# A change to a kernel

A Trainium2 kernel in Tile for eight cores. Each change is traced through the code before it is run; then its result is given, and at the end why.

## The inputs

From the reference program:

~~~python
D_MODEL = 1024
BATCH = 1
SEQ = 512
DEPTH = 2
D_MIX = D_MODEL
D_S5 = D_MIX // 2
S5_GROUP = 16
S5_GROUPS = D_S5 // S5_GROUP
S5_STATE = 64
DT_MIN = 0.001
DT_MAX = 0.1
D_GLA = D_MIX - D_S5
GLA_HEADS = 4
GLA_DV = D_GLA // GLA_HEADS
GLA_DK = GLA_DV // 2
GLA_KDIM = GLA_HEADS * GLA_DK
GLA_GATE_RANK = 16
GLA_GATE_NORM = 16.0
GLA_CHUNK = 64
D_IN = D_S5 + 2 * GLA_KDIM + 2 * D_GLA + GLA_GATE_RANK
D_FF = 256 * (-(-(8 * D_MODEL) // (3 * 256)))
EPS = 1e-6
kernel_name = "hymba_s5_gla_hybrid_trunk"
_drawn_inputs = setup_float32
def setup_float32(seed: int = 0) -> dict:
    key = jax.random.key(0)
    ks = jax.random.split(key, 22)
    n_idx = jnp.arange(S5_STATE, dtype=jnp.float32)
    lam_im = jnp.broadcast_to(jnp.pi * n_idx, (DEPTH, S5_GROUPS, S5_STATE))
    return {
        'x': _normal(ks[0], (BATCH, SEQ, D_MODEL), 1.0),
        'norm_mix': 1.0 + _normal(ks[1], (DEPTH, D_MODEL), 0.02),
        'w_in': _normal(ks[2], (DEPTH, D_MODEL, D_IN), D_MODEL ** -0.5),
        's5_lam_re': -0.5 + _normal(ks[3], (DEPTH, S5_GROUPS, S5_STATE), 0.01),
        's5_lam_im': lam_im + _normal(ks[4], (DEPTH, S5_GROUPS, S5_STATE), 0.01),
        's5_b_re': _normal(ks[5], (DEPTH, S5_GROUPS, S5_STATE, S5_GROUP), (2 * S5_GROUP) ** -0.5),
        's5_b_im': _normal(ks[6], (DEPTH, S5_GROUPS, S5_STATE, S5_GROUP), (2 * S5_GROUP) ** -0.5),
        's5_c_re': _normal(ks[7], (DEPTH, S5_GROUPS, S5_GROUP, S5_STATE), S5_STATE ** -0.5),
        's5_c_im': _normal(ks[8], (DEPTH, S5_GROUPS, S5_GROUP, S5_STATE), S5_STATE ** -0.5),
        's5_d': _normal(ks[9], (DEPTH, D_S5), 1.0),
        's5_log_step': jax.random.uniform(ks[10], (DEPTH, S5_GROUPS), jnp.float32,
                                          minval=math.log(DT_MIN), maxval=math.log(DT_MAX)),
        's5_w_glu': _normal(ks[11], (DEPTH, D_S5, D_S5), D_S5 ** -0.5),
        's5_b_glu': _normal(ks[12], (DEPTH, D_S5), 0.02),
        's5_out_norm': 1.0 + _normal(ks[13], (DEPTH, D_S5), 0.02),
        'gla_w_gate': _normal(ks[14], (DEPTH, GLA_GATE_RANK, GLA_KDIM), GLA_GATE_RANK ** -0.5),
        'gla_b_gate': _normal(ks[15], (DEPTH, GLA_KDIM), 0.1),
        'gla_out_norm': 1.0 + _normal(ks[16], (DEPTH, D_GLA), 0.02),
        'w_out': _normal(ks[17], (DEPTH, D_MIX, D_MODEL), D_MIX ** -0.5),
        'norm_ffn': 1.0 + _normal(ks[18], (DEPTH, D_MODEL), 0.02),
        'w_ffn_in': _normal(ks[19], (DEPTH, D_MODEL, 2 * D_FF), D_MODEL ** -0.5),
        'w_ffn_out': _normal(ks[20], (DEPTH, D_FF, D_MODEL), D_FF ** -0.5),
        'norm_final': 1.0 + _normal(ks[21], (D_MODEL,), 0.02),
    }
def setup_float32(seed=0):
    import zlib
    import numpy as np
    out = dict(_drawn_inputs(seed))
    spreads = {}
    factors = {'s5_lam_re': 8.0,
     's5_b_glu': 7.353,
     's5_out_norm': 3.119,
     'gla_out_norm': 5.718,
     'norm_ffn': 3.112,
     'norm_final': 2.749}
    for name, (base, spread) in spreads.items():
        noise = np.random.default_rng([zlib.crc32(name.encode()), seed]).standard_normal(out[name].shape)
        drawn = base * np.exp(spread * noise) if base else spread * noise
        out[name] = __import__('jax').numpy.asarray(drawn.astype(out[name].dtype))
    for name, factor in factors.items():
        out[name] = (out[name] * factor).astype(out[name].dtype)
    return out
def setup_inputs():
    return {k: jnp.asarray(v).astype(jnp.bfloat16) for k, v in setup_float32(0).items()}
~~~

## The kernel

This version passes the check below. Parts that the changes do not touch are left out, as marked.

~~~python
import heapq
import math
from concourse import mybir
import concourse.bass as bass
from concourse.masks import make_identity
A = mybir.ActivationFunctionType
O = mybir.AluOpType
BF = mybir.dt.bfloat16
F32 = mybir.dt.float32
GROUPS = [list(range(8))]
NL = 2
NH = 2
TB = 512 // NH
TR = TB // 8
L = 8
NC = TB // L
# ... lines 17 to 23 stand in the diff
    ax = ("core_a", "core_b", "hbm")
    return {
        "s5_lam_re": (None, ax, None),
        "s5_lam_im": (None, ax, None),
        "s5_b_re": (None, ax, None, None),
        "s5_b_im": (None, ax, None, None),
        "s5_c_re": (None, ax, None, None),
        "s5_c_im": (None, ax, None, None),
        "s5_d": (None, ax),
# ... lines 33 to 37 left out
class Ev:
    def __init__(self):
        self.t, self.waiters = None, []
class Join:
    def __init__(self, *gens):
        self.gens = gens
# ... lines 44 to 46 left out
NOWAIT = "nowait"
LAT = 0.15
class Order:
    def __init__(self):
        self.free = {}
# ... lines 52 to 54 left out
    def note(self, eng, cost, lat=LAT):
        st = max(self.ready, self.free.get(eng, 0.0))
        self.free[eng] = st + cost
        self.last = st + cost
        self.end = max(self.end, st + cost + lat)
# ... lines 60 to 63 left out
    def set(self, ev):
        self.evs.append(ev)
    def run(self, *gens):
        for bias, g in gens:
            self.push(Node(g, None, bias), 0.0)
        while self.heap:
            _, _, node = heapq.heappop(self.heap)
# ... lines 71 to 76 left out
            for ev in self.evs:
                ev.t = self.end
                for wnode in ev.waiters:
                    self.push(wnode, max(wnode.t, ev.t))
# ... lines 81 to 88 left out
            elif isinstance(y, Join):
# ... lines 90 to 92 left out
            elif isinstance(y, Ev):
                if y.t is None:
                    node.t = self.end
                    y.waiters.append(node)
                else:
                    self.push(node, max(self.end, y.t))
            elif y is NOWAIT:
                self.push(node, self.last)
            else:
                self.push(node, self.end + (y or 0.0))
class Eng:
    def __init__(self, eng, name, order):
        self.eng, self.name, self.order, self.inst = eng, name, order, None
    def cost(self, fn, out, a, k):
        n = 1
# ... lines 108 to 114 stand in the diff
            return 0.26 + n * 1.25e-3, LAT
# ... lines 116 to 122 stand in the diff
            self.inst = fn(*a, **k)
            out = a[0] if a else k["out"]
            c, lat = self.cost(name, out, a, k)
            self.order.note(self.name, c, lat)
            return self.inst
        return call
class K:
    def __init__(self, tc, ins, out):
        self.tc, self.nc, self.ins, self.out = tc, tc.nc, ins, out
        nc = self.nc
        self.o = Order()
        self.v = Eng(nc.vector, "DVE", self.o)
# ... lines 135 to 140 stand in the diff
        return self.w.tile(shape, F32, name=name)[:]
    def after(self, inst, anchor):
        self.tc.add_manual_dep(inst.ins, anchor.ins.name,
                               mybir.DependencyInfo(mybir.DependencyClass.Sync, mybir.DependencyReason.DATA), reason="pace")
    def loads_first(self):
        nc, ins, w = self.nc, self.ins, self.w
        sp, ac = nc.sync, nc.scalar
        self.pid = nc.sync.partition_id()
        pid = self.pid
        self.xrow = w.tile([NH * TR, 1024], BF, name="xrow")
        for h in range(NH):
            sp.dma_start(out=self.xrow[h * TR:(h + 1) * TR], in_=ins["x"][0, bass.ds(pid * TR + h * TB, TR), :])
        def small(eng, name, shape, src, dt=BF):
            t = w.tile(shape, dt, name=name)
# ... lines 155 to 158 left out
        self.wffo = [w.tile([128, 3, 1024], BF, name=f"wffo{l}") for l in range(NL)]
        self.wffi, self.wout = [], []
        self.grow = w.tile([40, 128], BF, name="grow")
        ac.dma_start(out=self.grow[0:16], in_=ins["norm_mix"].rearrange("l (k p) -> (l k) p", p=128))
        self.lstep = small(ac, "lstep", [128, NL * 4], ins["s5_log_step"].rearrange("l g -> (l g)").unsqueeze(0).partition_broadcast(128))
        self.lamr = small(ac, "lamr", [128, NL, 2], ins["s5_lam_re"].rearrange("l (j g) p -> (g p) l j", j=2))
        self.lami = small(ac, "lami", [128, NL, 2], ins["s5_lam_im"].rearrange("l (j g) p -> (g p) l j", j=2))
        po = nc.gpsimd
        po.dma_start(out=self.grow[16:32], in_=ins["norm_ffn"].rearrange("l (k p) -> (l k) p", p=128))
        po.dma_start(out=self.grow[32:40], in_=ins["norm_final"].rearrange("(k p) -> k p", p=128))
        for _ in self.load_win(0):
            pass
        self.bpar = [small(po, f"b{n}", [128, NL * 2, 16], ins[f"s5_b_{n}"].rearrange("l (j g) p h -> (g p) (l j) h", j=2)) for n in ("re", "im")]
        self.cnat = [small(po, f"c{n}nat", [128, 64], ins[f"s5_c_{n}"].rearrange("l g h p -> (l g h) p")) for n in ("re", "im")]
# ... lines 173 to 195 left out
        yield self.nc.sync.dma_start(out=self.wglu[l][:], in_=self.ins["s5_w_glu"][l].rearrange("(p g) n -> p g n", g=4))
    def load_out(self, l):
        self.wout.append(self.w.tile([128, 8, 1024], BF, name="wout"))
# ... lines 199 to 202 left out
    def load_ffi(self, l):
        self.wffi.append(self.w.tile([128, 8, 704], BF, name="wffi"))
# ... lines 205 to 209 left out
    def load_ffo(self, l):
        for kt, (m0, mn) in enumerate(FFT):
            yield self.nc.sync.dma_start(out=self.wffo[l][0:mn, kt, :], in_=self.ins["w_ffn_out"][l, m0:m0 + mn, :])
    def paced(self, loads, cost, gap):
        for i in loads:
# ... lines 215 to 218 left out
            o.note("DMA", cost, 0.0)
            o.end = max(o.last - 2.0, o.ready - 2.0)
            yield gap
    def loader(self):
        yield self.evHT
        yield from self.paced(self.load_glu(0), 1.6, 0.0)
        yield from self.paced(self.load_out(0), 1.6, 0.0)
        yield from self.paced(self.load_ffi(0), 1.1, 0.4)
        yield from self.paced(self.load_ffo(0), 0.7, 0.4)
        yield from self.paced(self.load_win(1), 0.75, 1.0)
        yield from self.paced(self.load_glu(1), 1.6, 2.0)
        yield from self.paced(self.load_ffo(1), 0.7, 1.5)
        yield self.evrows
        yield from self.paced(self.load_out(1), 1.6, 2.0)
        yield self.evffn
        yield from self.paced(self.load_ffi(1), 1.1, 1.5)
    def consts(self):
# ... lines 236 to 246 left out
        NK = L + 1 + NC + 1
        self.kvec = w.tile([128, NK], F32, name="kvec")
        g.iota(self.kvec[:, 0:L + 1], pattern=[[1, L + 1]], base=0, channel_multiplier=0, allow_small_or_imprecise_dtypes=True)
        g.iota(self.kvec[:, L + 1:NK], pattern=[[L, NC + 1]], base=0, channel_multiplier=0, allow_small_or_imprecise_dtypes=True)
        Ep = w.tile([128, 2, 2, L, 64], BF, name="Ep")
# ... lines 252 to 262 left out
        self.mask = w.tile([128, NP, 128], mybir.dt.uint16, name="mask")
        self.rst = w.tile([64, TB], F32, name="rst")
# ... lines 265 to 267 left out
        for h in range(NH):
            t = w.tile([128, NP, 128], BF, name=f"scm{h}")
            v.memset(t[:], 0.0)
            self.scm.append(t)
            t = w.tile([128, NP, 2, 64], BF, name=f"vpad{h}")
            v.memset(t[:], 0.0)
            self.vpad.append(t)
        v.memset(Bp[:], 0.0)
        self.pads = []
        for l in range(NL):
            Hp = w.tile([128, 2, 2, L + 1, 64], BF, name=f"Hp{l}")
            g.memset(Hp[:], 0.0)
            self.pads.append((Hp, Ep, Bp))
        self.V = []
        for h in range(NH):
            self.V.append(w.tile([128, 4, NC + 1], F32, name=f"V{h}"))
        self.Sst = []
        for h in range(NH):
            self.Sst.append(w.tile([64, 2 * NP + 1, 64], F32, name=f"Sst{h}"))
        v.memset(self.V[0][:, :, 0:1], 0.0)
        v.memset(self.Sst[0][:, 0, :], 0.0)
        self.D0 = []
        for l in range(NL):
            d = self.f([128, 4, NC + 1], f"D0_{l}")
            g.memset(d[:, :, 0:1], 0.0)
            self.D0.append(d)
    def s5_common(self):
        nc, w = self.nc, self.w
        v = self.v
        J = NL * 2
# ... lines 298 to 303 stand in the diff
            v.tensor_copy(lst[g2 * 64:(g2 + 1) * 64], ls4[g2 * 64:(g2 + 1) * 64, :, :, g2])
        st = f([128, J], "s_st")
        lam = self.lamr[:].rearrange("p l j -> p (l j)")
        lai = self.lami[:].rearrange("p l j -> p (l j)")
        self.act(st, lst[:].rearrange("p l j -> p (l j)"), A.Exp)
        den, t1, t2, fr, fi, am = (f([128, J], f"s_f{i}") for i in range(6))
        v.tensor_tensor(t1, lam, lam, O.mult)
        v.tensor_tensor(t2, lai, lai, O.mult)
        v.tensor_tensor(den, t1, t2, O.add)
        v.reciprocal(den, den)
        yield
        th = f([128, J], "s_th")
        v.scalar_tensor_tensor(th, lai, 1.0 / (2 * math.pi), st, O.mult, O.mult)
        ls = f([128, J], "s_ls")
        v.tensor_tensor(ls, lam, st, O.mult)
        ph = f([128, 2, J, NK], "s_ph")
        v.tensor_tensor(ph[:, 0], th.unsqueeze(2).broadcast_to([128, J, NK]), kv_[:].unsqueeze(1).broadcast_to([128, J, NK]), O.mult)
        v.tensor_scalar(ph[:, 1], ph[:, 0], 0.25, None, O.add)
        mg = f([128, J, L + 1], "s_mg")
        v.tensor_tensor(mg, ls.unsqueeze(2).broadcast_to([128, J, L + 1]), kv_[:, 0:L + 1].unsqueeze(1).broadcast_to([128, J, L + 1]), O.mult)
        M = 12582912.0
        TW = 6.283185
        rn = f([128, 2, J, NK], "s_rn")
        v.tensor_scalar(rn, ph, M, M, O.add, O.subtract)
# ... lines 328 to 334 stand in the diff
        Ar = f([128, J, L + 1], "s_Ar")
        Ai = f([128, J, L + 1], "s_Ai")
        v.tensor_tensor(Ar, mg, cs[:, :, 0:L + 1], O.mult)
        v.tensor_tensor(Ai, mg, sn[:, :, 0:L + 1], O.mult)
        ar1, ai1 = Ar[:, :, 1], Ai[:, :, 1]
        v.tensor_scalar(am, ar1, -1.0, None, O.add)
        v.tensor_tensor(t2, ai1, lai, O.mult)
        v.tensor_tensor(fi, ai1, lam, O.mult)
        v.tensor_tensor(t1, am, lam, O.mult)
# ... lines 344 to 348 left out
        def bc(a, n):
            return a.unsqueeze(2).broadcast_to([128, J, n])
        BB = f([128, 2, J, 16], "s_BB")
        u = [f([128, J, 16], f"s_u{i}") for i in range(4)]
        br, bi = self.bpar[0][:], self.bpar[1][:]
        v.tensor_tensor(u[0], br, bc(fr, 16), O.mult)
        v.tensor_tensor(u[1], bi, bc(fi, 16), O.mult)
        v.tensor_tensor(u[2], bi, bc(fr, 16), O.mult)
        v.tensor_tensor(u[3], br, bc(fi, 16), O.mult)
        v.tensor_tensor(BB[:, 0], u[0], u[1], O.subtract)
        v.tensor_tensor(BB[:, 1], u[2], u[3], O.add)
        cT = f([128, 2, J, 16], "s_cT")
        ncT = f([128, 2, J, 16], "s_ncT")
# ... lines 362 to 372 stand in the diff
        self.ac.copy(self.cosT, cs[:, :, L + 1:])
        self.ac.copy(self.sinT[:, :, 0, :], sn[:, :, L + 1:])
        self.act(self.sinT[:, :, 1, :], sn[:, :, L + 1:], A.Copy, scale=-1.0)
        self.ac.copy(self.sinT[:, :, 2, :], sn[:, :, L + 1:])
        for l in range(NL):
            for j in range(2):
                self.ac.copy(self.D0[l][:, 2 * j:2 * j + 2, 1:], mg[:, 2 * l + j, L:L + 1].unsqueeze(2).broadcast_to([128, 2, NC]))
        self.bg = []
        for l in range(NL):
            a = self.f([64, 1], f"bg{l}")
            b = self.f([64, 1], f"nbg{l}")
            self.ac.copy(a, self.bgate[:, l:l + 1])
            self.act(b, self.bgate[:, l:l + 1], A.Copy, scale=-1.0)
            self.bg.append((a, b))
        for i in range(NP):
            self.po.tensor_copy(self.mask[:, i, :], self.maskf[:])
        self.pw = (Ar, Ai, BB, cT, ncT)
        yield
    def cmul(self, eng, dst, l, nk, X, Y, nX, nY):
        Ar, Ai = self.pw[0:2]
        js = slice(2 * l, 2 * l + 2)
        shp = [128, 2, nk, 16]
        a_r = Ar[:, js, 0:nk].unsqueeze(3).broadcast_to(shp)
        a_i = Ai[:, js, 0:nk].unsqueeze(3).broadcast_to(shp)
        for ri in range(2):
            p1 = self.w.tile([128, 2, L + 1, 16], F32, name="cm1", bufs=2)
            p2 = self.w.tile([128, 2, L + 1, 16], F32, name="cm2", bufs=2)
            x, y = (X, Y) if ri == 0 else (nY, nX)
            eng.tensor_tensor(p1[:, :, 0:nk], a_r, x[:, js].unsqueeze(2).broadcast_to(shp), O.mult)
            eng.tensor_tensor(p2[:, :, 0:nk], a_i, y[:, js].unsqueeze(2).broadcast_to(shp), O.mult)
            yield
            for g2 in range(2):
                rows = slice(64 * g2, 64 * g2 + 64)
                for j in range(2):
                    c0 = (2 * j + g2) * 16
                    eng.tensor_tensor(dst[rows, j, ri, 0:nk, c0:c0 + 16], p1[rows, j, 0:nk], p2[rows, j, 0:nk],
                                      O.subtract if ri == 0 else O.add)
            yield
    def s5_in(self, l, eng):
        nc, w = self.nc, self.w
        v = self.v
        BB = self.pw[2]
        Hp, Ep, Bp = self.pads[l]
        yield from self.cmul(eng, Ep, l, L, BB[:, 0], BB[:, 1], BB[:, 0], BB[:, 1])
        G = w.tile([64, 2, 2, L, 128], BF, name=f"G{l}")
# ... lines 418 to 428 stand in the diff
        Ar, Ai, BB, cT, ncT = self.pw
        Hp, Ep, Bp = self.pads[l]
        for j in range(2):
            for g2 in range(2):
                rows = slice(64 * g2, 64 * g2 + 64)
# ... lines 434 to 440 stand in the diff
                self.pe.matmul(pk[:], lhsT=Bp[:, j, ri, :], rhs=Hp[:, j, ri, 0:L, :], start=(n == 0), stop=(n == 3))
                n += 1
        yield
        KL = w.tile([64, L, 64], BF, name=f"KL{l}")
        self.ac.copy(KL[:, 1:], pk[:, 1:])
# ... lines 446 to 462 stand in the diff
    def sigmoid_of(self, out, x, shape, nm):
        t = self.wk.tile(shape, F32, name=f"sg_{nm}")
        self.act(t[:], x, A.Exp, scale=-1.0)
        yield
        self.act(t[:], t[:], A.Ln, bias=1.0)
        yield
        self.act(out, t[:], A.Exp, scale=-1.0)
        yield
    def gather(self, out_ap, in_ap, stream, cost, rearrange=None, repeat=None, sizes=None):
        tc = self.tc
        with tc.collective(replica_groups=GROUPS, shared_outs=[out_ap], sems=1, stream=stream) as cc:
            (recv,) = cc.sems
            inc = cc.remote_dma_broadcast_einops(out_ap, in_ap, remote_sem=recv, rearrange=rearrange, repeat=repeat, sizes=sizes)
            cc.wait_inc(recv, inc, acquire=[out_ap])
        self.o.ready += 0.5
        self.o.note("DMA", cost, 0.35)
# ... lines 479 to 498 stand in the diff
        yield
# ... lines 500 to 505 stand in the diff
        HT = w.tile([128, 8, 8, T], BF, name="HT0")
        self.gather(HT[:].rearrange("p r k t -> p r (k t)"), ho[:].rearrange("p k t -> p (k t)"), "s0", 2.9, repeat="R p f -> S p R f")
        self.HT = [HT[:, :, :, i * TR:(i + 1) * TR] for i in range(NH)]
        self.o.set(self.evHT)
        yield
    def norm_send(self, h, gain):
        nc, v = self.nc, self.v
        x = self.x[h]
        sq = self.wk.tile([128, 8, TR], BF, name=f"sq{h}")
        self.act(sq[:], x[:], A.Square)
        xg = self.wk.tile([128, 8, TR], F32, name=f"xg{h}")
        v.tensor_tensor(xg[:], x[:], gain.unsqueeze(2).broadcast_to([128, 8, TR]), O.mult)
        yield
        r = yield from self.rstd(sq, 1024, 8, self.ones, h, "n")
        ho = self.wk.tile([128, 8, TR], BF, name=f"ho{h}")
        v.tensor_tensor(ho[:], xg[:], r[:].unsqueeze(1).broadcast_to([128, 8, TR]), O.mult)
        yield
        return ho
    def norm_ag(self, h, gain):
        ho = yield from self.norm_send(h, gain)
        HT = self.wk.tile([128, 8, 8, TR], BF, name=f"b4_{h}", bufs=2)
        self.gather(HT[:].rearrange("p r k t -> p r (k t)"), ho[:].rearrange("p k t -> p (k t)"), f"s{h}", 1.46,
                    repeat="R p f -> S p R f")
        self.HT[h] = HT
        yield
    def mixer(self, l, h):
# ... lines 532 to 539 stand in the diff
                self.pe.matmul(p[0:m].rearrange("p (r t) -> p r t", r=8), lhsT=W[:, k, c0:c0 + m], rhs=HT[:, :, k, :],
                                 start=(k == 0), stop=(k == 7))
        evq, evu, evk = Ev(), Ev(), Ev()
        def pe_in():
            for p, c0, m, ev in ((pq, 0, 80, evq), (pug, 80, 128, evu), (pkv, 208, 128, evk)):
                proj(p, c0, m)
# ... lines 546 to 551 stand in the diff
        yield ev
# ... lines 553 to 569 stand in the diff
                             skip_group_check=True)
        yield
        V = self.V[h]
        js = slice(2 * l, 2 * l + 2)
        c1 = self.cosT[:, js].unsqueeze(2).broadcast_to([128, 2, 2, NC + 1])
        sA = self.sinT[:, js, 0:2, :]
        sB = self.sinT[:, js, 1:3, :]
        Vr = V[:].rearrange("p (j r) c -> p j r c", j=2)
        t1 = wk.tile([128, 2, 2, NC + 1], F32, name=f"m1{h}")
# ... lines 579 to 584 stand in the diff
        Wt = wk.tile([128, 2, 2, NC + 1], F32, name=f"Wt{h}")
        v.tensor_tensor_scan(Wt[:].rearrange("p j r c -> p (j r c)"), self.D0[l].rearrange("p a c -> p (a c)"),
                             V[:].rearrange("p a c -> p (a c)"), 0.0, O.mult, O.add)
        yield
        v.tensor_tensor(t1[:], Wt[:], c1, O.mult)
        v.tensor_tensor(t2[:], Wt[:, :, ::-1, :], sB, O.mult)
        yield
        X = wk.tile([128, 2, 2, NC + 1], BF, name=f"X{h}")
        v.tensor_tensor(X[:], t1[:], t2[:], O.add)
        if h + 1 < NH:
            v.tensor_tensor(self.V[h + 1][:, :, 0:1].rearrange("p (j r) c -> p j r c", j=2),
                            t1[:, :, :, NC:], t2[:, :, :, NC:], O.add)
        yield
        n = 0
        for s in range(L):
            for j in range(2):
                for ri in range(2):
                    n += 1
                    self.pe.matmul(yv[:, :, s], lhsT=self.H[l][:, j, ri, s + 1, :], rhs=X[:, j, ri, 0:NC],
                                     start=False, stop=(n == 4 * L), skip_group_check=True)
# ... lines 605 to 610 stand in the diff
        self.yr[h] = yr
        self.evy[h] = Ev()
        self.o.set(self.evy[h])
        yield
    def mix_gla(self, l, h, pq, p2, og, evq, evk):
        nc, v, wk, ps, pb = self.nc, self.v, self.wk, self.ps, self.pb
        yield evq
        pkv, pg = p2[:, 0], p2[0:64, 1]
        gl = wk.tile([80, TB], BF, name=f"gl{h}")
        self.ac.copy(gl[64:80], pq[64:80])
# ... lines 621 to 624 left out
        zc = wk.tile([64, TB], F32, name=f"zc{h}")
        v.tensor_scalar(zc[:], pg, bg, -40.0, O.add, O.max)
        yield
        self.act(zc[:], zc[:], A.Exp, scale=-1.0)
        yield
        self.act(zc[:], zc[:], A.Ln, bias=1.0)
        kvn = wk.tile([128, TB], BF, name=f"kvn{h}")
        self.ac.copy(kvn[64:128], pkv[64:128])
        yield
        nl = wk.tile([64, TB], F32, name=f"nl{h}")
        v.scalar_tensor_tensor(nl[:], pg, nbg, zc[:], O.subtract, O.max, reverse0=True)
        cum = wk.tile([64, TB], F32, name=f"cum{h}")
        v.tensor_tensor_scan(cum[:], self.rst[:], nl[:], 0.0, O.mult, O.add)
        yield
        eq = wk.tile([64, TB], F32, name=f"eq{h}")
        ek = wk.tile([64, TB], F32, name=f"ek{h}")
        dec = wk.tile([64, 2 * NP], F32, name=f"dec{h}")
        self.act(ek[:], cum[:], A.Exp, scale=1.0 / 16)
        self.act(eq[:], cum[:], A.Exp, scale=-1.0 / 16, bias=self.lnq[0:64])
        self.act(dec[:], cum[:].rearrange("p (c t) -> p c t", t=64)[:, :, 63], A.Exp, scale=-1.0 / 16)
# ... lines 645 to 657 stand in the diff
        kvT = wk.tile([128, NP, 128], BF, name=f"kvT{h}")
        self.ac.copy(kvT[:], pT[:])
# ... lines 660 to 679 stand in the diff
            if last:
                break
            dst = S[:, c + 1, :]
            v.scalar_tensor_tensor(dst, S[:, c, :], dec[:, c:c + 1], Pd[:, c, :], O.mult, O.add)
            yield
        Sb = wk.tile([64, 2 * NP, 64], BF, name=f"Sb{h}")
        v.tensor_copy(Sb[:], S[:, 0:2 * NP, :])
        yield
        for c in range(2 * NP):
            self.pe.matmul(po[:, c * 64:(c + 1) * 64], lhsT=Sb[:, c, :], rhs=qd[:, c * 64:(c + 1) * 64],
                             start=False, stop=(c == 2 * NP - 1), skip_group_check=True)
        if h + 1 < NH:
            c = 2 * NP - 1
# ... lines 693 to 698 stand in the diff
                    rearrange="R (h g) S f -> S (R h) g f", sizes=dict(h=16))
        self.ogr[h] = ogr
        yield
    def rows_s5(self, l, h, mix):
        nc, v, wk, ps = self.nc, self.v, self.wk, self.ps
        shp = [128, 4, TR]
        yr = self.yr[h]
        c = 2 * math.sqrt(2 / math.pi)
        y2 = wk.tile(shp, F32, name=f"y2{h}")
        v.scalar_tensor_tensor(y2[:], yr[:], c * 0.044715, yr[:], O.mult, O.mult)
        yield
        v.scalar_tensor_tensor(y2[:], y2[:], c, yr[:], O.add, O.mult)
        yield
        v.tensor_scalar(y2[:], y2[:], -40.0, None, O.max)
        yield
        sg = wk.tile(shp, BF, name=f"sgy{h}")
        yield from self.sigmoid_of(sg[:], y2[:], shp, f"a{h}")
# ... lines 716 to 722 stand in the diff
            self.pe.matmul(pgl[:, m, :], lhsT=self.bglu[0:1, l, m::4], rhs=self.ones[0:1, 0:TR], start=False, stop=True)
# ... lines 724 to 729 stand in the diff
        ya = wk.tile(shp, BF, name=f"ya{h}")
        v.tensor_tensor(ya[:], yg[:], sg2[:], O.mult)
        yield
        sq = wk.tile(shp, BF, name=f"sqy{h}")
        v.tensor_tensor(sq[:], ya[:], ya[:], O.mult)
        yb = wk.tile(shp, BF, name=f"yb{h}")
        v.tensor_tensor(yb[:], ya[:], self.gs5[:, l].unsqueeze(2).broadcast_to(shp), O.mult)
        yield
        r = yield from self.rstd(sq, 512, 4, self.ones, h, "y")
        v.tensor_tensor(mix[:, 0:4], yb[:], r[:].unsqueeze(1).broadcast_to(shp), O.mult)
        yield
    def rows_gla(self, l, h, mix):
        nc, v, wk, ps = self.nc, self.v, self.wk, self.ps
        shp = [128, 4, TR]
        ogr = self.ogr[h]
        o, g_ = ogr[:, :, 0, :], ogr[:, :, 1, :]
        sqo = wk.tile(shp, BF, name=f"sqo{h}")
        v.tensor_tensor(sqo[:], o, o, O.mult)
        gcl = wk.tile(shp, BF, name=f"gcl{h}")
        v.tensor_scalar(gcl[:], g_, -40.0, None, O.max)
        yield
        sg3 = wk.tile(shp, BF, name=f"sgg{h}")
        yield from self.sigmoid_of(sg3[:], gcl[:], shp, f"c{h}")
        ro = yield from self.rstd(sqo, 128, 4, self.hones, h, "o")
        oa = wk.tile(shp, BF, name=f"oa{h}")
        v.tensor_tensor(oa[:], gcl[:], sg3[:], O.mult)
        yield
        v.tensor_tensor(oa[:], oa[:], o, O.mult)
        yield
        v.tensor_tensor(oa[:], oa[:], self.ggla[:, l].unsqueeze(2).broadcast_to(shp), O.mult)
        yield
        v.tensor_tensor(mix[:, 4:8], oa[:], ro[:].unsqueeze(1).broadcast_to(shp), O.mult)
        yield
    def rows(self, l, h):
# ... lines 764 to 770 stand in the diff
                                 start=(i == 0), stop=(i == 7))
# ... lines 772 to 777 stand in the diff
        nc, v, wk, ps, pb = self.nc, self.v, self.wk, self.ps, self.pb
        W = self.wffi[l]
# ... lines 780 to 786 stand in the diff
                                     lhsT=W[:, k, z * 352 + m0:z * 352 + m0 + mn], rhs=HT[:, :, k, :],
                                     start=(k == 0), stop=(k == 7))
            return p
        def silu(p, m0, mn):
            m = m0 // 128
            gc = wk.tile([128, TB], BF, name=f"fgc{h}", bufs=2)
            v.tensor_scalar(gc[0:mn], p[0:mn, 0], -40.0, None, O.max)
            yield
            t = wk.tile([128, TB], F32, name=f"ft{h}", bufs=2)
            s = wk.tile([128, TB], BF, name=f"fs{h}", bufs=2)
            self.act(t[0:mn], gc[0:mn], A.Exp, scale=-1.0)
            yield
            self.act(t[0:mn], t[0:mn], A.Ln, bias=1.0)
            yield
            self.act(s[0:mn], t[0:mn], A.Exp, scale=-1.0)
            yield
            v.tensor_tensor(s[0:mn], s[0:mn], gc[0:mn], O.mult)
# ... lines 804 to 814 stand in the diff
        def post(n):
            yield evs[n]
            yield from silu(*jobs[n])
# ... lines 818 to 861 stand in the diff
        dst = self.out[0, h * TB:(h + 1) * TB, :].rearrange("(r t) (j d) -> j t r d", r=8, j=J)
        for j in range(J):
            eng = nc.sync if j % 2 == 0 else nc.scalar
            eng.dma_start(out=dst[j], in_=ov[j * TR:(j + 1) * TR])
    def block(self, h):
        for l in range(NL):
            yield from self.mixer(l, h)
            yield
            yield from self.rows(l, h)
            if h == NH - 1 and l == 0:
                self.o.set(self.evrows)
                yield NOWAIT
            yield from self.norm_ag(h, self.normffn[:, l])
            yield from self.ffn(l, h)
            if h == NH - 1 and l == 0:
                self.o.set(self.evffn)
                yield NOWAIT
            if l + 1 < NL:
                yield from self.norm_ag(h, self.normmix[:, l + 1])
            else:
                yield from self.final(h)
    def s5_weights(self):
        yield from self.s5_common()
        yield Join(self.s5_in(0, self.v), self.s5_out(0, self.po))
        yield OFFS
        for l in range(1, NL):
            yield from self.s5_in(l, self.po)
            yield from self.s5_out(l, self.po)
    def stream(self, h):
        if h == 0:
            yield from self.first()
        else:
            yield self.evHT
            yield OFFB
        yield from self.block(h)
    def run(self):
# ... lines 898 to 903 stand in the diff
                tc.psum_pool(name="pb", bufs=2) as self.pb, tc.psum_pool(name="ps", bufs=1) as self.ps:
            nc.scalar.preload_act_table_set(ACTSET)
            self.loads_first()
            self.consts()
            with tc.manual_schedule(engines={E.PE, E.DVE, E.Activation, E.Pool}):
                self.o.run((0, self.stream(0)), (0, self.stream(1)), (0, self.s5_weights()), (0, self.loader()))
def kernel(tc, ins, outs):
    K(tc, ins, outs[0]).run()
~~~

## The check

Each version is built for the chip and then run in the instruction-level simulator with its race detector on. The run must end, and the outputs must be finite and agree with the reference within bounds. A version can fail by a data race, a semaphore race, a deadlock, NaN or inf, wrong values, a read of memory that it has not written, or a refusal by the build. The simulator fills memory that was never written with NaN and refuses most reads of bytes that still belong to an earlier tile. Tile gives a tile its slot at its first write; tiles of one tag take their slots in the order in which the code first writes them, while other ready work may be reordered; a deadlock over slots is found when the kernel is built.

## Change 1, to the kernel above

~~~diff
--- before.py
+++ after.py
@@ -17,7 +17,7 @@
 NP = TB // 128
 FFT = [(0, 128), (128, 128), (256, 96)]
 EPS = 1e-6
-OFFB = 6.0
+OFFB = 11.0
 OFFS = 8.0
 ACTSET = "natural_log_exp_and_others"
 def input_shard_spec():
@@ -108,7 +108,7 @@
         for d in out.shape[1:]:
             n *= d
         if self.name == "PE":
-            return max(0.026, n * 0.53e-3), 0.22
+            return max(0.027, n * 0.6e-3), 0.22
         if self.name == "ACT":
             return 0.07 + n * 0.84e-3 + (0.09 if "bias" in k else 0.0), LAT
         if self.name == "POOL":
@@ -116,7 +116,7 @@
         aps = [out] + [x for x in a[1:] if hasattr(x, "dtype")]
         wide = any(x.dtype == F32 for x in aps)
         f = 2.0 if "scan" in fn else 1.0 if wide or "scalar_tensor" in fn else 0.5
-        return 0.068 + n * 1.04e-3 * f, LAT
+        return (0.13 if "scalar_tensor" in fn else 0.068) + n * 1.04e-3 * f, LAT
     def __getattr__(self, name):
         fn = getattr(self.eng, name)
         def call(*a, **k):
@@ -135,6 +135,22 @@
         self.pe = Eng(nc.tensor, "PE", self.o)
         self.ac = Eng(nc.scalar, "ACT", self.o)
         self.po = Eng(nc.gpsimd, "POOL", self.o)
+        self.slots, self.slotw = {}, {}
+    def psum(self, shape, dt, kind, h):
+        tag = f"{kind}_{h}"
+        big = kind == "big"
+        self.slots.setdefault(tag, 2 if big else 1)
+        while not self.slots[tag]:
+            ev = Ev()
+            self.slotw.setdefault(tag, []).append(ev)
+            yield ev
+        self.slots[tag] -= 1
+        return (self.pb if big else self.ps).tile(shape, dt, name=tag, tag=tag)
+    def free(self, kind, h):
+        tag = f"{kind}_{h}"
+        self.slots[tag] += 1
+        if self.slotw.get(tag):
+            self.o.set(self.slotw[tag].pop(0))
     def act(self, out, in_, func, **kw):
         return self.ac.activation(out, in_, func, **kw)
     def f(self, shape, name):
@@ -298,6 +314,7 @@
         NK = L + 1 + NC + 1
         f = self.f
         kv_ = self.kvec
+        yield 2.8
         lst = w.tile([128, NL, 2], BF, name="lst")
         ls4 = self.lstep[:].rearrange("p (l j g) -> p l j g", j=2, g=2)
         for g2 in range(2):
@@ -328,7 +345,10 @@
         v.tensor_tensor(ph, ph, rn, O.subtract)
         self.act(mg, mg, A.Exp)
         yield
-        i1 = self.act(ph, ph, A.Sin, scale=TW)
+        yield self.evx
+        self.o.note("ACT", 1.28)
+        self.act(ph, ph, A.Sin, scale=TW)
+        self.o.free["ACT"] += 1.28
         nc.scalar.preload_act_table_set(ACTSET)
         sn, cs = ph[:, 0], ph[:, 1]
         yield
@@ -362,11 +382,12 @@
         for n in range(2):
             cd = w.tile([128, 2, 64], BF, name=f"cdup{n}")
             self.ac.copy(cd[:], self.cnat[n][:].unsqueeze(1).broadcast_to([128, 2, 64]))
-            pt = self.ps.tile([128, 128], BF, name="y2_1", tag="y2_1")
+            pt = yield from self.psum([128, 128], BF, "y2", 1)
             self.pe.transpose(pt[:], cd[:].rearrange("p a b -> p (a b)"), self.ident[:])
             for g2 in range(2):
                 rows = slice(64 * g2, 64 * g2 + 64)
                 self.ac.copy(cT[rows, n], pt[rows].rearrange("p (a g h) -> p a g h", a=J, g=2)[:, :, g2, :])
+            self.free("y2", 1)
         self.act(ncT, cT, A.Copy, scale=-1.0)
         self.cosT = f([128, J, NC + 1], "cosT")
         self.sinT = f([128, J, 3, NC + 1], "sinT")
@@ -418,11 +439,12 @@
         self.G.append(G)
         for j in range(2):
             for ri in range(2):
-                pt = self.pb.tile([64, L, 128], BF, name="big1", tag="big1")
+                pt = yield from self.psum([64, L, 128], BF, "big", 1)
                 for s in range(L):
                     self.pe.transpose(pt[:, s, :], Ep[:, j, ri, L - 1 - s, :], self.ident[:])
                 yield
                 (self.ac.copy if ri == 0 else v.tensor_copy)(G[:, j, ri], pt[:])
+                self.free("big", 1)
         self.o.set(self.evG[l])
     def s5_out(self, l, eng):
         nc, w, v = self.nc, self.w, self.v
@@ -434,7 +456,7 @@
                 c0 = (2 * j + g2) * 16
                 self.ac.copy(Bp[rows, j, :, c0:c0 + 16], BB[rows, :, 2 * l + j, :])
         yield from self.cmul(eng, Hp, l, L + 1, cT[:, 0], cT[:, 1], ncT[:, 0], ncT[:, 1])
-        pk = self.pb.tile([64, L, 64], F32, name="big1", tag="big1")
+        pk = yield from self.psum([64, L, 64], F32, "big", 1)
         n = 0
         for j in range(2):
             for ri in range(2):
@@ -446,17 +468,23 @@
         dc = self.f([64, 1], f"s_dc{l}")
         v.tensor_copy(dc, self.dcol[:, l:l + 1])
         v.scalar_tensor_tensor(KL[:, 0, :], self.ident[0:64, 0:64], dc, pk[:, 0, :], O.mult, O.add)
+        self.free("big", 1)
         self.H.append(Hp)
         self.KL.append(KL)
         self.o.set(self.evK[l])
+    def free_p1(self, h):
+        self.p1left[h] -= 1
+        if self.p1left[h] == 0:
+            self.free("big", h)
     def rstd(self, sq, n, nt, ones, h, nm, T=TR):
         nc = self.nc
-        pss = self.ps.tile([128, T], F32, name=f"y1_{h}", tag=f"y1_{h}")
+        pss = yield from self.psum([128, T], F32, "y1", h)
         for i in range(nt):
             self.pe.matmul(pss[:], lhsT=ones[:], rhs=sq[:, i, :], start=(i == 0), stop=(i == nt - 1))
         yield
         r = self.wk.tile([128, T], F32, name=f"rs_{nm}{h}")
         self.act(r[:], pss[:], A.Ln, scale=1.0 / n, bias=self.epsc[:])
+        self.free("y1", h)
         self.act(r[:], r[:], A.Exp, scale=-0.5)
         yield
         return r
@@ -479,20 +507,23 @@
     def first(self):
         nc, v, w, wk = self.nc, self.v, self.w, self.wk
         T = NH * TR
-        pt = self.ps.tile([128, 8, T], BF, name="y2_0", tag="y2_0")
+        yield 3.9
+        pt = yield from self.psum([128, 8, T], BF, "y2", 0)
         for k in range(8):
             self.pe.transpose(pt[:, k, :], self.xrow[:, k * 128:(k + 1) * 128], self.ident[0:T, 0:T])
-        pgn = self.ps.tile([128, 40], BF, name="y1_1", tag="y1_1")
+        pgn = yield from self.psum([128, 40], BF, "y1", 1)
         self.pe.transpose(pgn[:], self.grow[:], self.ident[0:40, 0:40])
         yield
         gains = self.f([128, 40], "gains")
         x0 = w.tile([128, 8, T], F32, name="x0")
         v.tensor_copy(x0[:], pt[:])
+        self.free("y2", 0)
         self.x = [x0[:, :, i * TR:(i + 1) * TR] for i in range(NH)]
         yield
         sq = w.tile([128, 8, T], BF, name="sq_x0")
         self.act(sq[:], x0[:], A.Square)
         self.ac.copy(gains, pgn[:])
+        self.free("y1", 1)
         self.normmix = gains[:, 0:16].rearrange("p (l k) -> p l k", l=NL)
         self.normffn = gains[:, 16:32].rearrange("p (l k) -> p l k", l=NL)
         self.normfin = gains[:, 32:40]
@@ -500,6 +531,7 @@
         xg = w.tile([128, 8, T], F32, name="xg_x0")
         v.tensor_tensor(xg[:], x0[:], self.normmix[:, 0].unsqueeze(2).broadcast_to([128, 8, T]), O.mult)
         r = yield from self.rstd(sq, 1024, 8, self.ones, 0, "x0", T)
+        self.o.set(self.evx)
         ho = w.tile([128, 8, T], BF, name="ho_x0")
         v.tensor_tensor(ho[:], xg[:], r[:].unsqueeze(1).broadcast_to([128, 8, T]), O.mult)
         yield
@@ -532,8 +564,8 @@
         nc, pb = self.nc, self.pb
         W = self.win[l]
         HT = self.HT[h]
-        p1 = pb.tile([128, 2, TB], F32, name=f"big{h}", tag=f"big{h}")
-        p2 = pb.tile([128, 2, TB], F32, name=f"big{h}", tag=f"big{h}")
+        p1 = yield from self.psum([128, 2, TB], F32, "big", h)
+        p2 = yield from self.psum([128, 2, TB], F32, "big", h)
         pq, pug, pkv = p1[:, 0], p1[:, 1], p2[:, 0]
         def proj(p, c0, m):
             for k in range(8):
@@ -546,6 +578,8 @@
                 self.o.set(ev)
                 yield NOWAIT
         og = self.wk.tile([64, 8, 2, TR], BF, name=f"og{h}")
+        self.p1left = self.p1left or {}
+        self.p1left[h] = 2
         yield Join(pe_in(), self.mix_gla(l, h, pq, p2, og, evq, evk), self.mix_s5(l, h, pug, og, evu))
     def mix_s5(self, l, h, pug, og, ev):
         nc, v, wk, ps = self.nc, self.v, self.wk, self.ps
@@ -553,17 +587,18 @@
         uT = wk.tile([64, TB], BF, name=f"uT{h}")
         v.tensor_copy(uT[:], pug[0:64])
         self.ac.copy(og[:, :, 1, :], pug[64:128].rearrange("p (s t) -> p s t", s=8))
+        self.free_p1(h)
         yield
         yield self.evG[l]
         uv = uT[:].rearrange("p (c s) -> p c s", s=L)
-        pU = ps.tile([128, 2, 2, NC], F32, name=f"y1_{h}", tag=f"y1_{h}")
+        pU = yield from self.psum([128, 2, 2, NC], F32, "y1", h)
         for j in range(2):
             for ri in range(2):
                 for s in range(L):
                     self.pe.matmul(pU[:, j, ri, :], lhsT=self.G[l][:, j, ri, s, :], rhs=uv[:, :, s],
                                      start=(s == 0), stop=(s == L - 1))
         yield self.evK[l]
-        py = ps.tile([64, TB], F32, name=f"y2_{h}", tag=f"y2_{h}")
+        py = yield from self.psum([64, TB], F32, "y2", h)
         yv = py[:].rearrange("p (c s) -> p c s", s=L)
         for k in range(L):
             self.pe.matmul(yv[:, :, k:], lhsT=self.KL[l][:, k, :], rhs=uv[:, :, 0:L - k], start=(k == 0), stop=False,
@@ -579,6 +614,7 @@
         t2 = wk.tile([128, 2, 2, NC + 1], F32, name=f"m2{h}")
         v.tensor_tensor(t1[:, :, :, 1:], pU[:], c1[:, :, :, 1:], O.mult)
         v.tensor_tensor(t2[:, :, :, 1:], pU[:, :, ::-1, :], sA[:, :, :, 1:], O.mult)
+        self.free("y1", h)
         yield
         v.tensor_tensor(Vr[:, :, :, 1:], t1[:, :, :, 1:], t2[:, :, :, 1:], O.add)
         yield
@@ -605,6 +641,7 @@
         yield
         ym = wk.tile([64, 8, TR], BF, name=f"ym{h}")
         self.ac.copy(ym[:].rearrange("p s t -> p (s t)"), py[:])
+        self.free("y2", h)
         yield
         yr = wk.tile([128, 4, TR], BF, name=f"yr{h}")
         self.gather(yr[:], ym[:], f"s{h}", 0.1, rearrange="R (h g) S f -> S (R h) g f", sizes=dict(h=16))
@@ -645,13 +682,15 @@
         yield
         qd = wk.tile([64, TB], BF, name=f"qd{h}")
         v.tensor_tensor(kvn[0:64], pkv[0:64], ek[:], O.mult)
-        yield
-        pT = ps.tile([128, NP, 128], BF, name=f"y1_{h}", tag=f"y1_{h}")
+        self.free("big", h)
+        yield
+        pT = yield from self.psum([128, NP, 128], BF, "y1", h)
         for i in range(NP):
             self.pe.transpose(pT[:, i, :], kvn[:, i * 128:(i + 1) * 128], self.ident[:])
         v.tensor_tensor(qd[:], pq[0:64], eq[:], O.mult)
-        yield
-        psc = pb.tile([128, NP, 128], F32, name=f"big{h}", tag=f"big{h}")
+        self.free_p1(h)
+        yield
+        psc = yield from self.psum([128, NP, 128], F32, "big", h)
         for i in range(NP):
             self.pe.matmul(psc[:, i, :], lhsT=kvn[0:64, i * 128:(i + 1) * 128], rhs=qd[:, i * 128:(i + 1) * 128],
                              start=True, stop=True)
@@ -660,20 +699,23 @@
         vpad = self.vpad[h]
         v.tensor_copy(vpad[0:64, :, 0, :], pT[0:64, :, 64:128])
         v.tensor_copy(vpad[64:128, :, 1, :], pT[64:128, :, 64:128])
+        self.free("y1", h)
         yield
         scm = self.scm[h]
         v.copy_predicated(scm[:], self.mask[:], psc[:])
-        pP = ps.tile([64, 2 * NP, 64], F32, name=f"y1_{h}", tag=f"y1_{h}")
+        self.free("big", h)
+        pP = yield from self.psum([64, 2 * NP, 64], F32, "y1", h)
         for i in range(NP):
             self.pe.matmul(pP[:, 2 * i:2 * i + 2, :], lhsT=kvT[:, i, 0:64], rhs=vpad[:, i], start=True, stop=True)
         yield
-        po = pb.tile([64, TB], F32, name=f"big{h}", tag=f"big{h}")
+        po = yield from self.psum([64, TB], F32, "big", h)
         for i in range(NP):
             self.pe.matmul(po[:, i * 128:(i + 1) * 128], lhsT=kvT[:, i, 64:128], rhs=scm[:, i, :], start=(i == 0), stop=False,
                              skip_group_check=True)
         S = self.Sst[h]
         Pd = wk.tile([64, 2 * NP, 64], F32, name=f"Pd{h}")
         v.tensor_tensor(Pd[:], pP[:], dec[:].unsqueeze(2).broadcast_to([64, 2 * NP, 64]), O.mult)
+        self.free("y1", h)
         yield
         for c in range(2 * NP):
             last = c == 2 * NP - 1
@@ -693,6 +735,7 @@
             v.scalar_tensor_tensor(self.Sst[h + 1][:, 0, :], S[:, c, :], dec[:, c:c + 1], Pd[:, c, :], O.mult, O.add)
         yield
         v.tensor_copy(og[:, :, 0, :], po[:].rearrange("p (s t) -> p s t", s=8))
+        self.free("big", h)
         yield
         ogr = wk.tile([128, 4, 2, TR], BF, name=f"ogr{h}")
         self.gather(ogr[:].rearrange("p g z t -> p g (z t)"), og[:].rearrange("p s z t -> p s (z t)"), f"s{h}", 0.2,
@@ -716,7 +759,7 @@
         yg = wk.tile(shp, BF, name=f"yg{h}")
         v.tensor_tensor(yg[:], yr[:], sg[:], O.mult)
         yield
-        pgl = ps.tile(shp, F32, name=f"y2_{h}", tag=f"y2_{h}")
+        pgl = yield from self.psum(shp, F32, "y2", h)
         for m in range(4):
             for g in range(4):
                 self.pe.matmul(pgl[:, m, :], lhsT=self.wglu[l][:, g, m::4], rhs=yg[:, g, :], start=(g == 0), stop=False)
@@ -724,6 +767,7 @@
         yield
         gc = wk.tile(shp, F32, name=f"gc{h}")
         v.tensor_scalar(gc[:], pgl[:], -40.0, None, O.max)
+        self.free("y2", h)
         yield
         sg2 = wk.tile(shp, BF, name=f"sgu{h}")
         yield from self.sigmoid_of(sg2[:], gc[:], shp, f"b{h}")
@@ -764,7 +808,7 @@
         nc, v, wk, ps = self.nc, self.v, self.wk, self.ps
         mix = wk.tile([128, 8, TR], BF, name=f"mix{h}")
         yield Join(self.rows_s5(l, h, mix), self.rows_gla(l, h, mix))
-        pw = ps.tile([128, 8, TR], F32, name=f"y2_{h}", tag=f"y2_{h}")
+        pw = yield from self.psum([128, 8, TR], F32, "y2", h)
         for m in range(8):
             for i, k in enumerate((4, 5, 6, 7, 0, 1, 2, 3)):
                 self.pe.matmul(pw[:, m, :], lhsT=self.wout[l][:, k, m * 128:(m + 1) * 128], rhs=mix[:, k, :],
@@ -772,6 +816,7 @@
         yield
         x2 = wk.tile([128, 8, TR], F32, name=f"xb{h}")
         v.tensor_tensor(x2[:], self.x[h][:], pw[:], O.add)
+        self.free("y2", h)
         self.x[h] = x2
         yield
     def ffn(self, l, h):
@@ -780,7 +825,7 @@
         HT = self.HT[h]
         hs = []
         def tile_in(m0, mn):
-            p = pb.tile([128, 2, TB], F32, name=f"big{h}", tag=f"big{h}")
+            p = yield from self.psum([128, 2, TB], F32, "big", h)
             for z in range(2):
                 for k in range(8):
                     self.pe.matmul(p[0:mn, z].rearrange("p (r t) -> p r t", r=8),
@@ -804,11 +849,12 @@
             yield
             hh = wk.tile([128, TB], BF, name=f"fh{m}{h}")
             v.tensor_tensor(hh[0:mn], s[0:mn], p[0:mn, 1], O.mult)
+            self.free("big", h)
             hs.append((hh, m, mn))
             yield
         def pe_in():
             for m0, mn in FFT:
-                p = tile_in(m0, mn)
+                p = yield from tile_in(m0, mn)
                 jobs.append((p, m0, mn))
                 self.o.set(evs[m0 // 128])
                 yield NOWAIT
@@ -818,44 +864,56 @@
         jobs, evs = [], [Ev() for _ in FFT]
         yield Join(pe_in(), post(0), post(1), post(2))
         msg = wk.tile([128, 8, 8, TR], BF, name=f"b4_{h}", bufs=2)
-        for b in range(4):
-            p = pb.tile([128, 2, TB], F32, name=f"big{h}", tag=f"big{h}")
-            for z in range(2):
-                m = 2 * b + z
-                for hh, kt, mn in hs:
-                    self.pe.matmul(p[:, z], lhsT=self.wffo[l][0:mn, kt, m * 128:(m + 1) * 128], rhs=hh[0:mn],
-                                     start=(kt == 0), stop=(kt == 2))
-            yield
-            o = msg[:, :, 2 * b:2 * b + 2, :].rearrange("p s m t -> p m s t")
-            i = p[:].rearrange("p m (s t) -> p m s t", s=8)
-            if b % 2 == 0:
-                self.ac.copy(o, i)
-            else:
-                v.tensor_copy(o, i)
-        yield
+        outs, evo = [], [Ev() for _ in range(4)]
+        def pe_out():
+            for b in range(4):
+                p = yield from self.psum([128, 2, TB], F32, "big", h)
+                for z in range(2):
+                    m = 2 * b + z
+                    for hh, kt, mn in hs:
+                        self.pe.matmul(p[:, z], lhsT=self.wffo[l][0:mn, kt, m * 128:(m + 1) * 128], rhs=hh[0:mn],
+                                       start=(kt == 0), stop=(kt == 2))
+                outs.append(p)
+                self.o.set(evo[b])
+                yield NOWAIT
+        def evac():
+            for b in range(4):
+                yield evo[b]
+                p = outs[b]
+                o = msg[:, :, 2 * b:2 * b + 2, :].rearrange("p s m t -> p m s t")
+                i = p[:].rearrange("p m (s t) -> p m s t", s=8)
+                if b % 2 == 0:
+                    self.ac.copy(o, i)
+                else:
+                    v.tensor_copy(o, i)
+                self.free("big", h)
+                yield 0.0 if b == 3 else NOWAIT
+        yield Join(pe_out(), evac())
         rcv = wk.tile([128, 8, 8, TR], BF, name=f"b4_{h}", bufs=2)
         self.gather(rcv[:].rearrange("p r m t -> p r (m t)"), msg[:].rearrange("p s m t -> p s (m t)"), f"s{h}", 1.46,
                     rearrange="R p S f -> S p R f")
         yield
-        pr = ps.tile([128, 8, TR], F32, name=f"y2_{h}", tag=f"y2_{h}")
+        pr = yield from self.psum([128, 8, TR], F32, "y2", h)
         for r in range(8):
             self.pe.matmul(pr[:], lhsT=self.ident[:], rhs=rcv[:, r], start=(r == 0), stop=(r == 7))
         yield
         x2 = wk.tile([128, 8, TR], F32, name=f"xa{h}")
         v.tensor_tensor(x2[:], self.x[h][:], pr[:], O.add)
+        self.free("y2", h)
         self.x[h] = x2
         yield
     def final(self, h):
         nc, v, wk, ps = self.nc, self.v, self.wk, self.ps
         ho = yield from self.norm_send(h, self.normfin)
         J = 128 // TR
-        pt = ps.tile([128, 8 // J, 128], BF, name=f"y2_{h}", tag=f"y2_{h}")
+        pt = yield from self.psum([128, 8 // J, 128], BF, "y2", h)
         for k in range(8):
             j = k // (8 // J)
             self.pe.transpose(pt[j * TR:(j + 1) * TR, k % (8 // J), :], ho[:, k, :], self.ident[:], tile_position=(0, j * TR))
         yield
         on = wk.tile([128, 1024 // J], BF, name=f"on{h}")
         v.tensor_copy(on[:], pt[:].rearrange("p k d -> p (k d)"))
+        self.free("y2", h)
         yield
         ov = wk.tile([128, 8, 1024 // J], BF, name=f"b4_{h}", bufs=2)
         self.gather(ov[:], on[:], f"s{h}", 1.46, repeat="R p f -> S p R f")
@@ -898,6 +956,8 @@
         nc, tc = self.nc, self.tc
         E = mybir.EngineType
         self.G, self.H, self.KL, self.evG, self.evK = [], [], [], [Ev() for _ in range(NL)], [Ev() for _ in range(NL)]
+        self.evx = Ev()
+        self.p1left = None
         self.HT, self.evHT, self.evrows, self.evffn = None, Ev(), Ev(), Ev()
         self.yr, self.ogr, self.evy = [None] * NH, [None] * NH, [None] * NH
         with tc.sbuf_pool(name="w", bufs=1) as self.w, tc.sbuf_pool(name="wk", bufs=1) as self.wk, \
~~~

### Trace

**Step 1. The hunks in order.**
- `OFFB` goes from 6.0 to 11.0: stream 1 starts later in the pacing model.
- `Eng.cost` changes constants for PE and for `scalar_tensor` on DVE. This affects emission order only.
- New `psum` and `free`: a counter per tag, two for `big_h`, one for `y1_h` and `y2_h`. Tags are renamed from `big0`/`big1` to `big_0`/`big_1`.
- `s5_common`: `yield 2.8`, a wait on `evx`, model time around the Sin, and `y2_1` taken through `psum`.
- `s5_in`, `s5_out`: `big_1` through `psum`.
- `free_p1`, `rstd`: `p1` is counted twice, and `y1_h` is counted.
- `first`: `yield 3.9`, `y2_0`, `y1_1`, and `evx` set.
- `mixer`, `mix_s5`, `mix_gla`: `p1`, `p2`, `pU`, `py`, `pT`, `psc`, `pP`, `po`.
- `rows_s5`, `rows`, `ffn`, `final`: `pgl`, `pw`, the FFN tiles, `pr`, `pt`. The FFN output loop is split into `pe_out` and `evac`.
- `run`: `evx` and `p1left` are created.

**Step 2. PSUM space.** Do the new tags add banks? `pb` has bufs=2 and the tags `big_0`, `big_1`, so four slots. `[128, 2, 256]` F32 is 2048 bytes, and `[64, 8, 128]` BF is also 2048 bytes, one bank each. `ps` has bufs=1 and four tags, so four slots. `rows` has `[128, 8, 32]` F32, 1 KiB; `pU` is `2*2*32*4` = 512 bytes. The total is 8 banks, all of PSUM. Every printed `pb.tile` or `ps.tile` outside `psum` is replaced. An old `big` tag in an omitted line would need banks beyond the eight, but none is visible.

**Step 3. Is each `free` after the last accessor in code order?** A free issued too early would put a new tile's first write ahead of an old reader.
- `p2`: `pg` is read by `zc` and `nl`; `pkv[64:128]` is copied between the two; `pkv[0:64]` is read by the `kvn` product, and the free follows it.
- `p1`: `pq` is read last by `qd`, then `free_p1`; `pug` is read by `uT` and the `og` copy, then `free_p1`. The count 2 reaches 0 only after both. `p1left[h] = 2` is set before the `Join`.
- `pT`: `kvT` and both `vpad` copies come first. `psc`: `copy_predicated`. `pP`: `Pd`. `po`: the `og` copy. `pU`: `t1`, `t2`. `py`: `ym`.
- `pgl`: `gc`. `pw`, `pr`: `x2`. FFN tile: `hh` reads `p[0:mn, 1]`, then the free. `pk`: `KL[:, 1:]`, then `KL[:, 0, :]`, then the free.

All hold. A slot's next writer is always emitted after the old tile's readers, so the slot dependencies point backwards.

**Step 4. Can a wake-up be lost?** `free` adds one and pops one waiter. Say another generator takes the slot before the waiter runs. The waiter finds 0 in `while not self.slots[tag]`, appends a new `Ev`, and the taker's own free pops it. Each free wakes one waiter, so a free slot never stands beside waiters with no wake-up pending.

**Step 5. Can generators hold and wait in a ring?** Stream 1 takes both `big_1` slots, then `mix_s5` waits for `evG[l]`, whose producer also needs `big_1`. But `free_p1` precedes `yield self.evG[l]`, and `mix_gla` frees `p2` without waiting for S5. So one slot returns, and `s5_in` proceeds.

Next, `mix_s5` may hold `y1_1` across `yield self.evK[l]` while `mix_gla` waits there for `pT`. At that point `p2` is already freed, so `s5_out` can take a `big_1` slot for `pk` and sets `evK`. Then `t1`, `t2` are emitted and `y1_1` is freed.

While a mixer holds `p1` and waits for `p2`, the other holders are `s5_in` or `s5_out`, whose tiles free after one yield. `mix_gla` holds `y1` while asking for `po`; by then `p2` and `psc` are freed, and `p1` too once `mix_s5` has passed its copies. No ring closes.

**Step 6. FFN loops.** `pe_in` takes slots for tiles 0 and 1; tile 2 waits until `post(0)` runs `self.free("big", h)`. `tile_in` is now a generator, and its caller uses `yield from`. Is `hs` still in `kt` order, as `start=(kt == 0)` requires? `post(1)` trails `post(0)` by 16 matmuls of about 0.15, and tile 2's projection starts only after a free, so 0, 1, 2 holds. `pe_out` takes b=0 and b=1; b=2 waits for `evac` to free b=0; b=3 follows b=1. `outs.append(p)` precedes `set(evo[b])`. All eight `m` blocks of `msg` are written before the `Join` ends and the gather reads it.

**Step 7. Are names set before use, now that `s5_common` starts later?** `mix_gla` presumably reads `self.bg` in the omitted lines 621 to 624, with no printed event guarding it. `s5_common` resumes at `evx`. The charge of 1.28 and the Sin of 0.35 (336 elements) put its last emission step roughly 1.8 after `evx`. Stream 0 after `evx` must pay a gather of `0.5 + 2.9 + 0.35`, and run 8 matmuls for `pq` (1.2 + 0.22) before `evq`, so about 5.2. The order holds with a margin near 3.4. Omitted lines 344 to 348 could shift this slightly. `mask` is emitted in the same step as `bg`. `cosT`, `sinT` and `D0` are read after `evG`/`evK`, which come after `s5_common`.

**Step 8. Carries between the streams.** `V[1][:, :, 0:1]` and `Sst[1][:, 0, :]` are written by stream 0 only; a stream 1 read in layer 0 emitted earlier would meet unwritten bytes. With POOL's `cmul` near 6, `evK[0]` falls about 8 after `evHT`, and stream 0 writes `V[1]` near +13. Its `mix_gla`, held up for `y1_0`, writes the `Sst[1]` carry near +15 or 16. Stream 1 starts at +11 and scans `V` no earlier than about +15; it reads `Sst[1][:, 0]` near +19. The larger `OFFB` is what covers the later S5 start. The reverse hazard, layer 1's write before stream 1's layer 0 read, is tens of microseconds away.

**Step 9. Weights by list.** `load_out(1)` follows stream 1's `evrows`. Stream 0 needs `self.wout[1]` a whole FFN, two exchanges and a mixer later, well over the 11 lag. `wffi[1]` after `evffn` has a mixer and rows as margin.

**Step 10. Sin and attributes.** `i1` is removed, and no printed line uses it. `preload_act_table_set(ACTSET)` still directly follows the Sin with no yield between, so a later Exp or Ln finds the shared set loaded; the Trainium skill's page "ScalarE: Activation LUTs" says that a miss writes wrong values silently, but that a load put before every activation that needs one normally prevents it. `self.o.free["ACT"]` exists after earlier ACT notes. `evx` and `p1left` are created before `o.run`. No new operand reaches Pool from PSUM.

**Step 11. Weighing.** No fault is followed to the end. The riskiest access is stream 1's scan of `V[1]` column 0, ordered only by pacing; `OFFB = 11.0` together with stream 0's `self.V[h + 1][:, :, 0:1]` write closes it by an estimated margin of some 2 µs. Next is `self.bg`. Slot counting makes deadlock less likely than before. The forecast is a pass, with residual risk in emission order.

Verdict before the run: it passes the check (chance of passing: 85 in 100).

### Result

The version passed the check.

## Why change 1 passed

A near version read memory that it had not written, or went out of bounds:

~~~text
concourse.bass_interp.WorkerFailure: Worker process crashed during simulation: 1 (exit code 1), 2 (exit code 1), 3 (exit code 1), 4 (exit code 1), 5 (exit code 1), 6 (exit code 1), 7 (exit code 1), 8 (exit code 1)
Worker 1 raised RuntimeError: Attempt to read data for sbuf tensor V1_199 (id: 45) accessed memory that's partially uninitialized
(The other workers' errors are in this exception's `raised`, and on stderr.)
~~~

From that version to this one:

~~~diff
--- before.py
+++ after.py
@@ -18,5 +18,5 @@
 FFT = [(0, 128), (128, 128), (256, 96)]
 EPS = 1e-6
-OFFB = 6.0
+OFFB = 11.0
 OFFS = 8.0
 ACTSET = "natural_log_exp_and_others"
~~~

The weakest place is the carry between the two streams. Column 0 of `self.V[1]` has no memset: only `v.memset(self.V[0][:, :, 0:1], 0.0)` is printed. Stream 0 writes that column with `v.tensor_tensor(self.V[h + 1][:, :, 0:1]...`, and stream 1 reads all of `V` in `v.tensor_tensor_scan(Wt[:]...`. No `Ev` joins the write to the read. For a read of an SBUF tile such as `V[1]`, Tile derives a data dependency only from a write traced earlier, so the scan must be emitted after the carry write. Only the modelled times in `Order`, and so the start offset `yield OFFB`, put it there.

The near version differs in one line, `OFFB = 6.0`. Its message names tensor `V1_199` as partially uninitialized at a read. That fits the scan being emitted before stream 0's carry: columns 1 onward were written by the add into `Vr[:, :, :, 1:]`, column 0 was not. The message does not name the instruction, but the scan is the only printed read of `V`. With `OFFB = 11.0` the carry comes first and the run passes.

The earlier kernel held 6.0 with the same unguarded pair; its other model costs and waits, without the added delays and slot waits, gave a passing order. The rule comes from the message and the code.

On a chip. No chip run of this version is shown, and a pass in the simulator leaves that open.

The trace in hindsight. Steps 8 and 11 decided it: they named the `V[1]` column 0 read, its lack of any order but pacing, and `OFFB` as the cover. Step 8's times (+13, +15) are estimates resting on omitted lines and the cost model; the result settles that the order holds, not the margin.

Step 7's margin of 3.4 for `self.bg` is likewise an estimate over left-out lines 344 to 348 and 621 to 624; the pass settles the order only.

Step 6's "about 0.15" per matmul agrees with `n * 0.6e-3` at 256 columns, 0.154. Step 2's eight banks recount correctly: four `big` slots and four `ps` slots.

To carry over. Where software-paced streams hand a value on without an event, and a change alters the modelled costs or start offsets, check that the first stream's write is still emitted before the second stream's first read.
